# Half the mLSTM chunk-state updates move into the second-half conv phase through a DRAM scratch; last output-gate units rebuild their operand sums

A Trainium2 kernel in Tile, reviewed for correctness before it was run.

## The reference

~~~python
import jax, jax.numpy as jnp
from jax import lax
import numpy as np
D_MODEL = 1024
BATCH = 1
SEQ = 2048
DEPTH = 1
GRID_W = 64
CTX_LEN = 256
POOL_WIDTH = 512
POOL_WINDOWS = (2, 4, 8, 16)
POOL_GROUPS = len(POOL_WINDOWS)
POOL_GROUP_DIM = POOL_WIDTH // POOL_GROUPS
MLSTM_HEADS = 4
QK_HEAD_DIM = 64
V_HEAD_DIM = 128
QK_WIDTH = MLSTM_HEADS * QK_HEAD_DIM
MLSTM_WIDTH = MLSTM_HEADS * V_HEAD_DIM
N_GATES = 4 * MLSTM_HEADS
MIX_WIDTH = POOL_WIDTH + MLSTM_WIDTH
IN_WIDTH = POOL_WIDTH + 2 * QK_WIDTH + 2 * MLSTM_WIDTH + N_GATES
CONV_W = 3
CHUNK = 64
D_FF = -(-8 * D_MODEL // (3 * 256)) * 256
EPS = 1e-6
kernel_name = 'hybrid_pool_mlstm_dit_block'
def rmsnorm(x, g):
    xf = x.astype(jnp.float32)
    y = xf * lax.rsqrt(jnp.mean(xf * xf, axis=-1, keepdims=True) + EPS)
    return (y * g.astype(jnp.float32)).astype(x.dtype)
def modulate(h, shift, scale):
    return h * (1 + scale) + shift
def short_conv(u, w):
    pad = CONV_W // 2
    t = u.shape[1]
    up = jnp.pad(u, ((0, 0), (pad, pad), (0, 0)))
    return sum(w[j] * up[:, j:j + t] for j in range(CONV_W))
def pool_mixer(u, pool_w, pool_scale):
    length = u.shape[-2]
    pos = jnp.arange(length)
    uf = u.astype(jnp.float32)
    cs = jnp.cumsum(uf, axis=-2)
    cs = jnp.concatenate([jnp.zeros_like(cs[..., :1, :]), cs], axis=-2)
    outs = []
    for gi, win in enumerate(POOL_WINDOWS):
        lo = jnp.clip(pos - win // 2, 0, length - 1)
        hi = jnp.clip(pos + win // 2 - 1, 0, length - 1)
        sl = slice(gi * POOL_GROUP_DIM, (gi + 1) * POOL_GROUP_DIM)
        csg = cs[..., sl]
        s = jnp.take(csg, hi + 1, axis=-2) - jnp.take(csg, lo, axis=-2)
        cnt = (hi - lo + 1).astype(jnp.float32)[:, None]
        d = (s / cnt - uf[..., sl]).astype(u.dtype)
        outs.append(jnp.einsum('...lc,cd->...ld', d, pool_w[gi]))
    return jnp.concatenate(outs, axis=-1) * pool_scale
def mlstm_chunk_scan(q, k, v, i_pre, logf, state):
    bsz, nh, t, _ = q.shape
    dv = v.shape[-1]
    nc = t // CHUNK
    mask = jnp.tril(jnp.ones((CHUNK, CHUNK), dtype=bool))
    def to_chunks(a):
        a = a.reshape(a.shape[:2] + (nc, CHUNK) + a.shape[3:])
        return jnp.moveaxis(a, 2, 0)
    def step(carry, xs):
        c0, n0, m0 = carry
        qc, kc, vc, ic, fc = xs
        b = jnp.cumsum(fc, axis=-1)
        dmat = jnp.where(mask, b[..., :, None] - b[..., None, :] + ic[..., None, :], -jnp.inf)
        inter = b + m0[..., None]
        m = jnp.maximum(inter, jnp.max(dmat, axis=-1))
        s = jnp.einsum('bhjd,bhsd->bhjs', qc, kc) * jnp.exp(dmat - m[..., None])
        w_inter = jnp.exp(inter - m)
        num = jnp.einsum('bhjs,bhsv->bhjv', s, vc) + w_inter[..., None] * jnp.einsum('bhvd,bhjd->bhjv', c0, qc)
        den = jnp.sum(s, axis=-1) + w_inter * jnp.einsum('bhd,bhjd->bhj', n0, qc)
        h = num / jnp.maximum(jnp.abs(den), jnp.exp(-m))[..., None]
        bl = b[..., -1]
        wk = bl[..., None] - b + ic
        m_new = jnp.maximum(bl + m0, jnp.max(wk, axis=-1))
        decay = jnp.exp(bl + m0 - m_new)
        wk = jnp.exp(wk - m_new[..., None])
        c_new = decay[..., None, None] * c0 + jnp.einsum('bhs,bhsv,bhsd->bhvd', wk, vc, kc)
        n_new = decay[..., None] * n0 + jnp.einsum('bhs,bhsd->bhd', wk, kc)
        return (c_new, n_new, m_new), h
    xs = (to_chunks(q), to_chunks(k), to_chunks(v), to_chunks(i_pre), to_chunks(logf))
    state, hs = lax.scan(step, state, xs)
    hs = jnp.moveaxis(hs, 0, 2).reshape(bsz, nh, t, dv)
    return hs, state
def zero_state(bsz):
    return (jnp.zeros((bsz, MLSTM_HEADS, V_HEAD_DIM, QK_HEAD_DIM), jnp.float32),
            jnp.zeros((bsz, MLSTM_HEADS, QK_HEAD_DIM), jnp.float32),
            jnp.zeros((bsz, MLSTM_HEADS), jnp.float32))
def mlstm_bidir(q, k, v, gates, st_f, st_b):
    bsz, t, _ = gates.shape
    g = jnp.transpose(gates.astype(jnp.float32).reshape(bsz, t, 4, MLSTM_HEADS), (2, 0, 3, 1))
    i_f, i_b = g[0], g[1]
    lf_f, lf_b = jax.nn.log_sigmoid(g[2]), jax.nn.log_sigmoid(g[3])
    h_f, st_f = mlstm_chunk_scan(q, k, v, i_f, lf_f, st_f)
    fl = lambda a: jnp.flip(a, axis=2)
    h_b, st_b = mlstm_chunk_scan(fl(q), fl(k), fl(v), fl(i_b), fl(lf_b), st_b)
    return h_f + fl(h_b), st_f, st_b
def heads(a, d):
    bsz, t, _ = a.shape
    return jnp.transpose(a.reshape(bsz, t, MLSTM_HEADS, d), (0, 2, 1, 3)).astype(jnp.float32)
def project(h, w_in, conv_qk, gate_bias):
    p = h @ w_in
    o1 = POOL_WIDTH
    o2 = o1 + 2 * QK_WIDTH
    o3 = o2 + MLSTM_WIDTH
    o4 = o3 + MLSTM_WIDTH
    pool_in = p[..., :o1]
    qk = jax.nn.silu(short_conv(p[..., o1:o2], conv_qk))
    q = heads(qk[..., :QK_WIDTH], QK_HEAD_DIM) * (QK_HEAD_DIM ** -0.5)
    k = heads(qk[..., QK_WIDTH:], QK_HEAD_DIM)
    v = heads(p[..., o2:o3], V_HEAD_DIM)
    o = p[..., o3:o4]
    gates = p[..., o4:] + gate_bias
    return pool_in, q, k, v, o, gates
def mlstm_output(hm, o, head_norm):
    hn = hm * lax.rsqrt(jnp.mean(hm * hm, axis=-1, keepdims=True) + EPS)
    bsz, _, t, _ = hm.shape
    hn = jnp.transpose(hn, (0, 2, 1, 3)).reshape(bsz, t, MLSTM_WIDTH).astype(o.dtype)
    return hn * head_norm * jax.nn.sigmoid(o)
def swiglu(h, w_up, w_down):
    u = h @ w_up
    g, a = jnp.split(u, 2, axis=-1)
    return (jax.nn.silu(g) * a) @ w_down
def setup_inputs(seed: int = 0) -> dict:
    key = jax.random.key(seed)
    ks = jax.random.split(key, 20)
    f32 = jnp.float32
    nrm = lambda k, shape, s: jax.random.normal(k, shape, f32) * s
    gate_i = nrm(ks[7], (DEPTH, 2 * MLSTM_HEADS), 0.1)
    gate_f = 3.0 + 3.0 * jax.random.uniform(ks[8], (DEPTH, 2 * MLSTM_HEADS), f32)
    return {
        'x': nrm(ks[0], (BATCH, SEQ, D_MODEL), 1.0),
        'c': nrm(ks[1], (BATCH, D_MODEL), 1.0),
        'ctx': nrm(ks[2], (BATCH, CTX_LEN, D_MODEL), 1.0),
        'c_ctx': nrm(ks[3], (D_MODEL,), 1.0),
        'w_ada': nrm(ks[4], (DEPTH, D_MODEL, 6 * D_MODEL), D_MODEL ** -0.5),
        'b_ada': nrm(ks[5], (DEPTH, 6 * D_MODEL), 0.02),
        'norm1': 1.0 + nrm(ks[6], (DEPTH, D_MODEL), 0.02),
        'w_in': nrm(ks[9], (DEPTH, D_MODEL, IN_WIDTH), D_MODEL ** -0.5),
        'conv_qk': nrm(ks[10], (DEPTH, CONV_W, 2 * QK_WIDTH), CONV_W ** -0.5),
        'gate_bias': jnp.concatenate([gate_i, gate_f], axis=-1),
        'pool_w': nrm(ks[11], (DEPTH, POOL_GROUPS, POOL_GROUP_DIM, POOL_GROUP_DIM), POOL_GROUP_DIM ** -0.5),
        'pool_scale': 1.0 + nrm(ks[12], (DEPTH, POOL_WIDTH), 0.02),
        'head_norm': 1.0 + nrm(ks[13], (DEPTH, MLSTM_WIDTH), 0.02),
        'w_out': nrm(ks[14], (DEPTH, MIX_WIDTH, D_MODEL), MIX_WIDTH ** -0.5),
        'norm2': 1.0 + nrm(ks[15], (DEPTH, D_MODEL), 0.02),
        'w_up': nrm(ks[16], (DEPTH, D_MODEL, 2 * D_FF), D_MODEL ** -0.5),
        'w_down': nrm(ks[17], (DEPTH, D_FF, D_MODEL), D_FF ** -0.5),
        'norm_f': 1.0 + nrm(ks[18], (D_MODEL,), 0.02),
    }
def reference(x, c, ctx, c_ctx, w_ada, b_ada, norm1, w_in, conv_qk, gate_bias, pool_w,
              pool_scale, head_norm, w_out, norm2, w_up, w_down, norm_f):
    bsz, t, _ = x.shape
    rows = t // GRID_W
    xc = ctx
    for l in range(DEPTH):
        last = l == DEPTH - 1
        mod = (jax.nn.silu(c) @ w_ada[l] + b_ada[l])[:, None, :]
        sh1, sc1, g1, sh2, sc2, g2 = jnp.split(mod, 6, axis=-1)
        mod_c = jax.nn.silu(c_ctx) @ w_ada[l] + b_ada[l]
        csh1, csc1, cg1, csh2, csc2, cg2 = jnp.split(mod_c, 6, axis=-1)
        hx = modulate(rmsnorm(x, norm1[l]), sh1, sc1)
        hc = modulate(rmsnorm(xc, norm1[l]), csh1, csc1)
        px, qx, kx, vx, ox, gx = project(hx, w_in[l], conv_qk[l], gate_bias[l])
        pc, qc, kc, vc, oc, gc = project(hc, w_in[l], conv_qk[l], gate_bias[l])
        hc_m, st_f, st_b = mlstm_bidir(qc, kc, vc, gc, zero_state(bsz), zero_state(bsz))
        hx_m, _, _ = mlstm_bidir(qx, kx, vx, gx, st_f, st_b)
        pool_x = pool_mixer(px.reshape(bsz, rows, GRID_W, POOL_WIDTH), pool_w[l], pool_scale[l])
        pool_x = pool_x.reshape(bsz, t, POOL_WIDTH)
        mix_x = jnp.concatenate([pool_x, mlstm_output(hx_m, ox, head_norm[l])], axis=-1) @ w_out[l]
        x = x + g1 * mix_x
        x = x + g2 * swiglu(modulate(rmsnorm(x, norm2[l]), sh2, sc2), w_up[l], w_down[l])
        if not last:
            pool_c = pool_mixer(pc, pool_w[l], pool_scale[l])
            mix_c = jnp.concatenate([pool_c, mlstm_output(hc_m, oc, head_norm[l])], axis=-1) @ w_out[l]
            xc = xc + cg1 * mix_c
            xc = xc + cg2 * swiglu(modulate(rmsnorm(xc, norm2[l]), csh2, csc2), w_up[l], w_down[l])
    return rmsnorm(x, norm_f)
_drawn_inputs = setup_inputs
def setup_inputs(seed=0):
    import zlib
    import numpy as np
    out = dict(_drawn_inputs(seed))
    spreads = {}
    factors = {'ctx': 22.919,
     'c_ctx': 11.539,
     'norm1': 5.38,
     'pool_scale': 6.681,
     'head_norm': 64.0,
     'norm2': 14.811,
     'norm_f': 8.294}
    for name, (base, spread) in spreads.items():
        noise = np.random.default_rng([zlib.crc32(name.encode()), seed]).standard_normal(out[name].shape)
        drawn = base * np.exp(spread * noise) if base else spread * noise
        out[name] = __import__('jax').numpy.asarray(drawn.astype(out[name].dtype))
    for name, factor in factors.items():
        out[name] = (out[name] * factor).astype(out[name].dtype)
    return out
~~~

## The kernel before

This version passed the check below.

Parts that the change does not touch are left out, as marked.

~~~python
from contextlib import ExitStack
import concourse.bass as bass
import concourse.tile as tile
from concourse import mybir
from concourse.masks import make_identity
from concourse._compat import with_exitstack
F32 = mybir.dt.float32
F32R = mybir.dt.float32r
BF16 = mybir.dt.bfloat16
AF = mybir.ActivationFunctionType
ALU = mybir.AluOpType
PSUM = bass.MemoryType.PSUM
DRAM = bass.MemoryType.DRAM
EPS = 1e-6
BIG = 1e30
@with_exitstack
def tile_hybrid_block(ctx: ExitStack, tc: tile.TileContext, x, c, cx, c_ctx, w_ada, b_ada, norm1, w_in, conv_qk,
                      gate_bias, pool_w, pool_scale, head_norm, w_out, norm2, w_up, w_down, norm_f, out):
    nc = tc.nc
    P = 128
    T, D = x.shape[1], x.shape[2]
    TC = cx.shape[1]
    KD = D // P
    NB = T // 512
    NCH = T // P
    NCC = TC // P
    DFF = w_down.shape[1]
    NF = DFF // P
# ... lines 29 to 32 left out
    O_Q, O_K, O_V, O_O, O_G = 512, 768, 1024, 1536, 2048
    def pool(name, bufs=1, side="left"):
        return tc.tile_pool(name=name, bufs=bufs, side=side, reuse_waits="tile")
    def psum(name, bufs):
        return tc.tile_pool(name=name, bufs=bufs, space=PSUM, reuse_waits="tile")
    def r32(ap):
        return ap.bitcast(F32)
    base = ctx.enter_context(tc.tile_pool(name="base", bufs=1))
    cst = ExitStack()
    const = cst.enter_context(tc.tile_pool(name="const", bufs=1))
    dram = ctx.enter_context(tc.tile_pool(name="dram", bufs=1, space=DRAM))
    ident = const.tile([P, P], F32, name="ident")
    make_identity(nc, ident)
    ones = const.tile([P, P], F32, name="ones")
    nc.vector.memset(ones, 1.0)
    nhalf = base.tile([P, 8], F32, name="nhalf")
    nc.vector.memset(nhalf, -0.5)
    NV = 48 + 8 + 8 + 4 + 4 + 12
    vecs = const.tile([P, NV], F32, name="vecs")
    C_BADA, C_N1, C_N2, C_PS, C_HN, C_CV = 0, 48, 56, 64, 68, 72
    gbias = const.tile([P, 16], F32, name="gbias")
    scv = const.tile([P, 2, KD], F32, name="scv")
    sc4 = const.tile([P, KD, 4], F32R, name="sc4")
    scz = const.tile([P, KD, 4], F32, name="scz")
    nc.vector.memset(scz.rearrange("p k w -> p (k w)"), 0.0)
    keep = ExitStack()
    rwp = keep.enter_context(pool("rw", 3))
    vtp = keep.enter_context(pool("vt", 4))
    p1 = ExitStack()
    pfs = ExitStack()
    gps = pfs.enter_context(psum("gps", 1))
    tp = p1.enter_context(psum("tp", 3))
    mm = p1.enter_context(psum("mm", 4))
    ep = ExitStack()
    early = ep.enter_context(pool("early", 1, "right"))
    crow = early.tile([16, P], F32, name="crow")
    nc.sync.dma_start(crow[0:8], c.rearrange("o (k p) -> (o k) p", p=P))
    nc.sync.dma_start(crow[8:16], c_ctx.rearrange("(k p) -> k p", p=P))
    nc.scalar.activation(crow, crow, AF.Silu)
    pv = gps.tile([P, 512], F32, name="gps")
    nc.tensor.transpose(out=pv[:, :16], in_=crow, identity=ident[:16, :16])
    nc.vector.tensor_copy(scv.rearrange("p w k -> p (w k)"), pv[:, :16])
    scp = scv.rearrange("p w k -> p k w")
# ... lines 76 to 78 left out
    def small_vectors():
        rows = early.tile([P, P], F32, name="rows")
# ... lines 81 to 83 left out
        nc.scalar.dma_start(rows[C_CV:C_CV + 12], conv_qk.rearrange("j (k p) -> (j k) p", p=P))
        nc.scalar.dma_start(gbias, gate_bias.to_broadcast([P, 16]))
        pv = gps.tile([P, 512], F32, name="gps")
        nc.tensor.transpose(out=pv[:, :NV], in_=rows[:NV, :], identity=ident[:NV, :NV])
        nc.vector.tensor_copy(vecs, pv[:, :NV])
    A1 = const.tile([P, 2, KD], F32, name="A1")
    B1 = const.tile([P, 2, KD], F32, name="B1")
    A2 = const.tile([P, KD], F32, name="A2")
    B2 = const.tile([P, KD], F32, name="B2")
    s_q = dram.tile([256, T], F32, name="s_q")
    s_k = dram.tile([256, T], F32, name="s_k")
    s_kc = dram.tile([256, TC], F32, name="s_kc")
    s_v = dram.tile([T, 516], F32, name="s_v")
    s_vc = dram.tile([TC, 516], F32, name="s_vc")
    s_so = dram.tile([512, T], F32, name="s_so")
    s_pm = dram.tile([512, T], F32, name="s_pm")
    s_R = dram.tile([NCH, 2, 4, P], F32, name="s_R")
    s_W = dram.tile([NCH, 2, 4, P], F32, name="s_W")
    s_x1 = dram.tile([T, D], F32, name="s_x1")
    s_ha = dram.tile([2, P, 7, 4, 512], F32, name="s_ha")
    s_hc = dram.tile([P, 3, 2, 4, 512], F32, name="s_hc")
    s_hb = dram.tile([2, P, 7, 4, 512], F32, name="s_hb")
    s_act = dram.tile([7, NF // 2, P, 2, 512], F32, name="s_act")
    s_t = dram.tile([7, NF // 2, P, 512], F32, name="s_t")
    s_g = dram.tile([4, D], F32, name="s_g")
    s_w = dram.tile([6, 4, 2, P, 512], F32, name="s_w")
    s_e = dram.tile([NCH // 2, P, 512], F32, name="s_e")
    tokq = const.tile([P, 3, 2, 4, NCH], F32, name="tokq")
    wkc = const.tile([P, 2, 4, NCC], F32, name="wkc")
    decx = const.tile([P, 4, NCH], F32, name="decx")
    decc = const.tile([P, 4, NCC], F32, name="decc")
    m_fin = const.tile([1, 8], F32, name="m_fin")
    def rstd_of(sp, ss, n, ncol, pfx):
        ms = sp.tile([P, ncol], F32, name=pfx + "ms")
        nc.vector.tensor_scalar(ms, ss, 1.0 / n, EPS, op0=ALU.mult, op1=ALU.add)
        rs = sp.tile([P, ncol], F32, name=pfx + "rs")
        nc.gpsimd.tensor_tensor(rs, ms, nhalf[:, :ncol], op=ALU.pow)
        return rs
    def split(src, hi, lo, eng_hi, eng_lo):
        if eng_hi is nc.scalar:
            nc.scalar.copy(hi, src)
        else:
            eng_hi.tensor_copy(hi, src)
        eng_lo.tensor_tensor(lo, src, r32(hi), op=ALU.subtract)
    def gate_chain(sp, psp, GI, GF, PP, nch, is_ctx):
        doff = PP // 2
        pi = psp.tile([P, 512], F32, name="gps")
        nc.tensor.transpose(out=pi[:PP, 0:P], in_=GI, identity=ident)
        nc.tensor.transpose(out=pi[:PP, P:2 * P], in_=GF, identity=ident)
        gi = sp.tile([PP, P], F32, name="gi")
        gf = sp.tile([PP, P], F32, name="gf")
        nc.vector.tensor_copy(gi, pi[:PP, 0:P])
        nc.vector.tensor_copy(gf, pi[:PP, P:2 * P])
        ab = sp.tile([PP, P], F32, name="ab")
# ... lines 138 to 140 left out
        lf = sp.tile([PP, P], F32, name="lf")
        nc.vector.scalar_tensor_tensor(lf, gf, 0.0, ab, op0=ALU.min, op1=ALU.subtract)
        b = sp.tile([PP, P], F32, name="b")
        ml = sp.tile([PP, P], F32, name="ml")
# ... lines 145 to 150 left out
        lm = sp.tile([PP, 2], F32, name="lm")
# ... lines 152 to 157 left out
        pr = psp.tile([P, 512], F32, name="gps")
        nc.tensor.matmul(pr[0:1, 0:PP], lhsT=lm[:, 0:1], rhs=ident[:PP, :PP], start=True, stop=True)
        nc.tensor.matmul(pr[0:1, PP:2 * PP], lhsT=lm[:, 1:2], rhs=ident[:PP, :PP], start=True, stop=True)
        eb = sp.tile([1, 2, 4, nch + 1], F32, name="eb")
        em = sp.tile([1, 2, 4, nch + 1], F32, name="em")
        nc.vector.memset(eb, -BIG)
        if is_ctx:
            nc.vector.memset(em, 0.0)
        else:
# ... lines 167 to 173 left out
        ms = sp.tile([1, 2, 4, nch + 1], F32, name="mst")
        fl = "p d h c -> p (d h c)"
        nc.vector.tensor_tensor_scan(out=ms.rearrange(fl), data0=eb.rearrange(fl), data1=em.rearrange(fl),
                                     initial=0.0, op0=ALU.add, op1=ALU.max)
        if is_ctx:
            nc.vector.tensor_copy(m_fin.rearrange("p (d h) -> p d h", d=2), ms[:, :, :, nch])
        rw = sp.tile([1, 3, PP], F32, name="rw")
# ... lines 181 to 189 left out
        pc = psp.tile([P, 512], F32, name="gps")
        for q in range(2):
            nc.tensor.matmul(pc[:PP, q:q + 1], lhsT=rw[0:1, q, :], rhs=ones[0:1, 0:1], start=True, stop=True)
        nc.tensor.matmul(pc[:, P:P + PP], lhsT=ones[0:1, :], rhs=rw[0:1, 2, :], start=True, stop=True)
        cols = sp.tile([PP, 2], F32, name="gcols")
        nc.vector.tensor_copy(cols, pc[:PP, 0:2])
        dec = decc if is_ctx else decx
        for d in range(2):
            pp = slice(d * 64, d * 64 + 64)
# ... lines 199 to 201 left out
        m = sp.tile([PP, P], F32, name="m")
        nc.vector.scalar_tensor_tensor(m, b, cols[:, 0:1], ml, op0=ALU.add, op1=ALU.max)
        ci = sp.tile([PP, P], F32, name="ci")
        nc.vector.tensor_tensor(ci, gi, b, op=ALU.subtract)
        wk = sp.tile([PP, P], F32, name="wk")
        nc.scalar.activation(wk, ci, AF.Exp, bias=cols[:, 1:2])
        yield
        pt = psp.tile([P, 512], F32, name="gps")
        if is_ctx:
            nc.tensor.transpose(out=pt[:, 0:PP], in_=wk, identity=ident[:PP, :PP])
            for d in range(2):
                nc.vector.tensor_copy(wkc[:, d],
                                      pt[:, d * doff:d * doff + 4 * nch].rearrange("p (h c) -> p h c", c=nch))
            return
        R = sp.tile([PP, P], F32, name="R")
        nc.vector.tensor_tensor(R, b, m, op=ALU.subtract)
        W = sp.tile([PP, P], F32, name="W")
        nc.scalar.activation(W, R, AF.Exp, bias=cols[:, 0:1])
        gd = sp.tile([PP, P], F32, name="gd")
# ... lines 221 to 231 left out
    ORDER = [0, 1, 4, 3, 5, 2, 6]
    TH = T // 2
    small_done = []
    def load_rows(sm, xp, src, rows):
        xs = []
        ss = sm.tile([P, 2], F32, name="ss")
        for i, r in enumerate(rows):
            xt = xp.tile([P, D], F32, name="xt")
            nc.scalar.dma_start(xt, src[r * P:(r + 1) * P, :])
            jk = sm.tile([P, D], BF16, name="jk", bufs=1)
# ... lines 242 to 247 left out
    def turn(psp, name, xs, d0, d1, a, b):
        for k0 in range(0, KD, 2):
            pt = psp.tile([P, 512], F32, name=name)
# ... lines 251 to 269 left out
    gat = const.tile([P, NCH, 16], F32, name="gat")
# ... lines 271 to 275 left out
    wvh = wvp.tile([P, KD, 2, 264], F32R, name="wvh")
    wvl = wvp.tile([P, KD, 2, 264], F32R, name="wvl")
# ... lines 278 to 292 left out
    def v_tile():
        vst = sm.tile([P, 4, 129], F32, name="vst", bufs=2)
        nc.gpsimd.memset(vst[:, :, 128:129], 1.0)
        return vst
    def v_chunk(q, e, gdst, dst):
        vst = v_tile()
        for b in range(2):
            pv = mm.tile([P, 512], F32, name="mm")
# ... lines 301 to 303 left out
    cgat = sm.tile([P, NCC, 16], F32, name="cgat", bufs=1)
    qc = [qp.tile([P, KD, 2, P], F32R, name=n) for n in ("qh", "ql")]
    hbc = qp.tile([P, 7, 4, P], F32, name="hb")
    hbs = hbc[:, 0:6:5], hbc[:, 1:3]
    pvs = [[mm.tile([P, 512], F32, name="mm") for b in range(2)] for i in range(NCC)]
    with pool("adap", 4, "right") as ap_:
        xc, turned = None, None
        for g in range(4):
            ks = range(2 * g, 2 * g + 2)
            pm = tp.tile([P, 512], F32, name="tp")[0:4, :]
            for k in range(KD):
                wt = ap_.tile([P, 512], F32, name="wada", bufs=12)
# ... lines 316 to 320 left out
                else:
                    wh = ap_.tile([P, 512], F32R, name="adh", bufs=6)
                    wl = ap_.tile([P, 512], F32R, name="adl", bufs=6)
# ... lines 324 to 326 left out
                if g == 0 and k == 1:
                    small_vectors()
                    wgs = sm.tile([P, KD, 2, 8], F32, name="wgs", bufs=1)
# ... lines 330 to 336 left out
            st = xp.tile([P, D], F32, name="xt")
# ... lines 338 to 340 left out
            mrow = ap_.tile([4, 512], F32, name="mrow", bufs=2)
            nc.scalar.copy(mrow, pm)
            pt = gps.tile([P, 512], F32, name="gps")
            for m in range(4):
                nc.tensor.transpose(out=pt[:, 4 * m:4 * m + 4], in_=mrow[:, m * P:(m + 1) * P], identity=ident[0:4, 0:4])
            mod = ap_.tile([P, 4, 4], F32, name="mod", bufs=2)
# ... lines 347 to 378 left out
    BLK = {0: 0, 1: 1, 2: 5}
    def b_tile(j):
        n = {5: 2, 2: 5}.get(j, j)
        return (bpa if n < 3 else bpc if n == 5 else bpb).tile([P, 2, 4, 512], F32R, name=f"h{n}")
    def prep_pair(xs, p_):
        half, i = divmod(p_, 4)
        isl = slice(i * P, (i + 1) * P)
        hb = qp.tile([P, 7, 4, P], F32, name="hb")
        for _ in turn(tp, "tp", xs, hb[:, 0:6:5], hb[:, 1:3], A1[:, 0], B1[:, 0]):
            pass
        qs = [qp.tile([P, KD, 2, P], F32R, name=n) for n in ("qh", "ql")]
# ... lines 390 to 417 left out
    NP = NCH // 2
    with pool("ctxp", 1, "right") as cp:
        xs = load_rows(sm, xp, x, pair_rows(0))
        GI = cp.tile([P, 64], F32, name="cGI")
        GF = cp.tile([P, 64], F32, name="cGF")
# ... lines 423 to 428 left out
        for i in range(2):
            next(gates)
            st = rwp.tile([P, KD, P], F32, name="raw")
# ... lines 432 to 435 left out
            for kh in range(2):
                hi, lo = (vtp.tile([P, 4, P], F32R, name="vt") for _ in range(2))
                split(st[:, 4 * kh:4 * kh + 4], hi, lo, nc.scalar, nc.vector)
                ck.append((hi, lo))
            pk = mm.tile([P, 512], F32, name="mm")
# ... lines 441 to 446 left out
            pre = cp.tile([P, TC + 2], F32, name="cpre")
# ... lines 448 to 450 left out
            cy = cp.tile([P, TC], F32, name="cy")
# ... lines 452 to 455 left out
    onr = const.tile([P, P], F32R, name="onr")
    nc.vector.tensor_copy(onr, ones)
    def ada_acc(seg, n, sp, bufs):
        cs = slice(seg * D + n * 512, seg * D + (n + 1) * 512)
        acc = sp.tile([P, 544], F32, name="adacc")[:, 0:512]
        for k in range(KD):
            wt = sp.tile([P, 512], F32, name="adaw", bufs=bufs)
# ... lines 463 to 468 left out
        ah, al = (sp.tile([P, 512], F32R, name="adaw", bufs=bufs) for _ in range(2))
        split(acc, ah, al, nc.scalar, nc.vector)
        def finish(psp, pname, **kw):
            row = sp.tile([P, 544], F32, name="adacc")[0:1, 0:512]
            nc.sync.dma_start(row, b_ada[:, cs])
            ps = psp.tile([P, 512], F32, name=pname, **kw)
# ... lines 475 to 480 left out
    def load_B(src, j, stp, name, bufs=3):
# ... lines 482 to 488 left out
        for k in range(4):
            st = stp.tile([P, 512], F32, name=name if isinstance(name, str) else name[k % 2], bufs=bufs)
# ... lines 491 to 493 left out
    for p_ in range(NP):
# ... lines 495 to 506 left out
        if p_ == NP - 2:
            load_B(s_ha[0], 2, vtp, "vt", 4)
    pn.close()
    bpb = pB.enter_context(pool("hBb", 1, "right"))
    def operands(raws, wp, early=2, keep_=None, kept=None):
        SUMS = (4, 3, 5, 2)
        if kept is not None:
            def fetch(i):
                if i in SUMS:
                    ops = [wp[0].tile([P, 4, P], F32R, name=n, bufs=5) for n in ("wh", "wl")]
                    for e, t in enumerate(ops):
                        with tc.issue_after(raw_last[0].ins):
                            nc.sync.dma_start(r32(t.rearrange("p k c -> p (k c)")), kept[SUMS.index(i), e])
                    return tuple(ops)
                src = raws[0][:, 4 * i:4 * i + 4] if i < 2 else raws[1]
                if i < early:
                    hi, lo = (vtp.tile([P, 4, P], F32R, name="vt") for _ in range(2))
                else:
                    hi = wp[0].tile([P, 4, P], F32R, name="wh", bufs=5)
                    lo = wp[0].tile([P, 4, P], F32R, name="wl", bufs=5)
                split(src, hi, lo, nc.scalar, nc.vector)
                return hi, lo
            return fetch
        A11, A12, A21, A22 = (raws[i][:, 4 * j:4 * j + 4] for i in range(2) for j in range(2))
        mem = {}
        def wsum(a, b, op):
            t = wp[0].tile([P, 4, P], F32, name="ws", bufs=3)
            nc.vector.tensor_tensor(t, a, b, op=op)
            return t
        def make(i):
# ... lines 537 to 542 left out
            if i < early:
                hi, lo = (vtp.tile([P, 4, P], F32R, name="vt") for _ in range(2))
            else:
                hi = wp[0].tile([P, 4, P], F32R, name="wh", bufs=5)
                lo = wp[0].tile([P, 4, P], F32R, name="wl", bufs=5)
            split(src, hi, lo, nc.scalar, nc.vector)
            if keep_ is not None and i in SUMS:
                for e, t in enumerate((hi, lo)):
                    nc.sync.dma_start(keep_[SUMS.index(i), e], r32(t.rearrange("p k c -> p (k c)")))
            return hi, lo
        return make
    hook, mm_last = [None], [None]
    def product(ps, A, B, first):
        ah, al = A
        for k in range(4):
            st, kw = first and k == 0, dict(skip_group_check=not first)
            nc.tensor.matmul(ps, lhsT=ah[:, k], rhs=B[:, 0, k], start=st, stop=False, **kw)
            nc.tensor.matmul(ps, lhsT=ah[:, k], rhs=B[:, 1, k], start=False, stop=False, **kw)
            mm_last[0] = nc.tensor.matmul(ps, lhsT=al[:, k], rhs=B[:, 0, k], start=False, stop=(k == 3), **kw)
            if k == 1 and hook[0]:
                hook[0]()
    def unit(A, psp, tmp, sink):
        pa = psp.tile([P, 512], F32, name="pa")
        pb = psp.tile([P, 512], F32, name="pb", bufs=1)
        pg = psp.tile([P, 512], F32, name="pg")
        B = Btile
        product(pa, A[0], B[0], True)
        p1_ = tmp.tile([P, 512], F32, name="p1")
        nc.scalar.copy(p1_, pa)
        yield
        product(pb, A[1], B[1], True)
        sink(0, 0, pb, p1_)
        yield
        product(pa, A[4], B[2], False)
        u2 = tmp.tile([P, 512], F32, name="u2")
        nc.scalar.copy(u2, pa)
        yield
        product(pg, A[3], B[3], True)
        p5 = tmp.tile([P, 512], F32, name="p5")
        nc.scalar.copy(p5, pg)
        yield
        product(pa, A[5], B[4], False)
# ... lines 585 to 593 left out
    def load_raws(srcs, other=None, kept=False):
        raws = []
        for src in srcs:
            if other is not None and raws:
                st = other.tile([P, KD, P], F32, name="rawx")
            else:
                st = rwp.tile([P, KD, P], F32, name="raw")
            if kept and raws:
                st, src = st[:, 0:4], src[4 * P:]
            with tc.issue_after(n_last.ins):
                raw_last[0] = nc.sync.dma_start(st, src.rearrange("(k p) c -> p k c", p=P))
            raws.append(st)
        return raws
    def run_units(units, psp, wp, tmp, fetch, bg=None):
        for n, (srcs, sink, after, w, half) in enumerate(units):
            if half:
                make = operands(load_raws(srcs, kept=True), [wp], kept=s_w[w])
            else:
                make = operands(load_raws(srcs), [wp], keep_=s_w[w])
            A = {}
            for j, i in enumerate(ORDER):
                A[i] = make(i)
                if n == 0 and Btile[j] is None:
                    fetch(j)
            for j, _ in enumerate(unit(A, psp, tmp, sink)):
                if bg and (n, j) in bg:
                    bg.pop((n, j))()
            after()
    pf = ExitStack()
    wp = pf.enter_context(pool("wp", 1))
    tmp = pf.enter_context(pool("tmp", 1))
    p1.close()
    p1 = ExitStack()
    pu_ = p1.enter_context(psum("pup", 2))
    tpp = ExitStack()
    tp = tpp.enter_context(psum("tp1", 2))
    edge = const.tile([P, 4, 2], F32, name="edge")
    def in_cols(c0):
        return [w_in[:, c0 + r * P:c0 + (r + 1) * P] for r in range(2)]
    def conv_unit(bp, half, i0):
        pre = [bp.tile([P, TH + 3], F32, name=f"pre{r}") for r in range(2)]
        for r in range(2):
            if half == 0:
                nc.gpsimd.memset(pre[r][:, 1:2], 0.0)
            else:
                nc.gpsimd.tensor_copy(pre[r][:, 0:2], edge[:, i0 + r])
                nc.gpsimd.memset(pre[r][:, TH + 2:TH + 3], 0.0)
        def sink(r, n, ps, sb):
            o = pre[r][:, 2 + n * 512:2 + (n + 1) * 512]
            if sb is None:
                nc.scalar.copy(o, ps)
            else:
                nc.vector.tensor_tensor(o, ps, sb, op=ALU.add)
        def after():
            for r in (0, 1):
                i = i0 + r
                rows = (s_q, s_k)[i // 2][i % 2 * P:(i % 2 + 1) * P]
                y = bp.tile([P, TH + 1], F32, name="y", bufs=2)
                if half == 0:
# ... lines 653 to 657 left out
                nc.sync.dma_start(rows[:, t0:t0 + n], y[:, :n])
        return in_cols(O_Q + i0 * P), sink, after, i0 // 2, half
    def pool_units(bp):
        for _ in range(3):
            bp.tile([P, 512], F32, name="pd", bufs=3)
        icnt = bp.tile([P, 4, 2, 8], F32, name="icnt")
# ... lines 664 to 669 left out
        pw = bp.tile([P, 4, P], F32, name="pw")
        nc.sync.dma_start(pw, pool_w.rearrange("g c d -> c g d"))
        pu = [bp.tile([P, 8, 80], F32, name=f"pu{i}") for i in range(2)]
# ... lines 673 to 675 left out
        def pool_mm(g, b, d):
            pq = tp.tile([P, 512], F32, name="tp")
            nc.tensor.matmul(pq, lhsT=pw[:, g], rhs=d, start=True, stop=True)
            nc.scalar.activation(d, pq, AF.Copy, scale=vecs[:, C_PS + g:C_PS + g + 1])
            nc.scalar.dma_start(s_pm[g * P:(g + 1) * P, b * 512:(b + 1) * 512], d)
        def sink_of(g0, half):
            def sink(r, n, ps, sb):
                g, b = g0 + r, 2 * half + n
                while len(todo) >= 2:
                    pool_mm(*todo.pop(0))
                u = pu[cnt[0] % 2]
                cnt[0] += 1
                uu = u[:, :, 8:72]
                ps = ps.rearrange("p (r t) -> p r t", t=64)
                if sb is None:
                    nc.scalar.copy(uu, ps)
                else:
                    nc.vector.tensor_tensor(uu, ps, sb.rearrange("p (r t) -> p r t", t=64), op=ALU.add)
                cur, n = u, 80
                for l in range(g + 1):
                    s = 1 << l
                    nxt = bp.tile([P, 8, 80], F32, name="pacc", bufs=2)
# ... lines 698 to 701 left out
                d = bp.tile([P, 512], F32, name="pd", bufs=3)
                dv = d.rearrange("p (r t) -> p r t", t=64)
                for e, o, w in ((0, 0, hw), (1, 65 - hw, hw - 1)):
                    if w:
                        c_ = cur[:, :, 8 - hw + o:8 - hw + o + w]
                        nc.vector.tensor_tensor(c_, c_, icnt[:, g, e, 0:w][:, None, :].to_broadcast([P, 8, w]),
                                                op=ALU.mult)
                nc.vector.scalar_tensor_tensor(dv, cur[:, :, 8 - hw:72 - hw], 1.0 / (2 * hw), uu, op0=ALU.mult,
                                               op1=ALU.subtract)
                todo.append((g, b, d))
            return sink
        def after():
            pass
        def flush():
            while todo:
                pool_mm(*todo.pop(0))
        return lambda half: [(in_cols(0), sink_of(0, half), after, 2, half),
                             (in_cols(256), sink_of(2, half), flush if half else after, 3, half)]
    last_act, copies = [None], []
    def o_unit(tmp, half, i0):
        def sink(r, n, ps, so):
            b, i = 2 * half + n, i0 + r
            if so is None:
                so = tmp.tile([P, 512], F32, name="p1")
# ... lines 726 to 729 left out
            nc.scalar.dma_start(s_so[i * P:(i + 1) * P, b * 512:(b + 1) * 512], so)
        return in_cols(O_O + i0 * P), sink, lambda: None, 4 + i0 // 2, half
    for half in range(2):
        if half:
            Btile = [None] * 7
        def fetch(j):
            if ORDER[j] < 3:
                load_B(s_hc, j, None, None)
            else:
                load_B(s_ha[half], j, wp, "hst")
        if half == 0:
            padr = ExitStack()
            adr = padr.enter_context(pool("adr2", 1))
            fins = []
            def acc(seg, n):
                return lambda: fins.append(ada_acc(seg, n, adr, 5))
            def fin():
                fins.pop()(tp, "tp")
            with pool("cvp", 1) as bp:
                run_units([conv_unit(bp, half, i0) for i0 in (2, 0)], pu_, wp, tmp, fetch, {(1, 0): acc(3, 0)})
            with pool("gp", 1) as gp:
                GI = gp.tile([P, P], F32, name="GI")
                GF = gp.tile([P, P], F32, name="GF")
# ... lines 753 to 757 left out
                nc.gpsimd.affine_select(out=mask[:, 1], in_=mask[:, 1], pattern=[[-1, P]], compare_op=ALU.is_ge, fill=-BIG, base=0,
                                        channel_multiplier=1)
                gates = gate_chain(gp, gps, GI, GF, P, NCH, False)
                step = lambda: next(gates, None)
                run_units([o_unit(tmp, half, i0) for i0 in (0, 2)], pu_, wp, tmp, fetch,
                          {(0, 0): step, (0, 2): fin, (0, 3): acc(3, 1), (0, 4): step, (1, 0): step, (1, 2): fin,
                           (1, 3): acc(4, 0), (1, 4): step})
            plp = ExitStack()
            plu = pool_units(plp.enter_context(pool("plp", 1)))
            run_units(plu(0), pu_, wp, tmp, fetch, {(0, 3): fin, (0, 4): acc(4, 1), (1, 5): fin})
        else:
            run_units(plu(1), pu_, wp, tmp, fetch, {(0, 3): acc(2, 0), (1, 3): fin, (1, 4): acc(2, 1)})
            plp.close()
            rxp = pf.enter_context(pool("rx", 1, "right"))
            with pool("cvp", 1) as bp:
                run_units([conv_unit(bp, half, i0) for i0 in (2, 0)], pu_, wp, tmp, fetch, {(0, 3): fin})
            padr.close()
    tpp.close()
    def dma_kv(kp, sk, sv, cc, bufs, vp=None):
        kT = kp.tile([P, 2, P], F32, name="kT", bufs=bufs)
        nc.sync.dma_start(kT, sk[:, cc * P:(cc + 1) * P].rearrange("(t p) c -> p t c", p=P))
        vt = vp.tile([P, 4, 129], F32, name="vta", bufs=2) if vp else vtp.tile([P, 4, 129], F32, name="vt")
        nc.sync.dma_start(vt.rearrange("p h v -> p (h v)"), sv[cc * P:(cc + 1) * P, :])
        return kT, vt
    pst = p1.enter_context(psum("pst", 1))
    pj = ExitStack()
    kvp = pj.enter_context(pool("kvp", 1))
    SC = kvp.tile([P, NCC, 4, 129], F32, name="SC")
    bp = pj.enter_context(pool("pja", 1))
    tmps = (tmp, bp)
    seq = [(True, cc) for cc in range(NCC)] + [(False, cc) for i in range(NCH // 2) for cc in (i, NCH - 1 - i)]
    todo_kv, loaded = list(seq), []
    def load_ahead():
        if todo_kv:
            is_ctx, cc = todo_kv.pop(0)
            src = (s_kc, s_vc) if is_ctx else (s_k, s_v)
            kp = bp if not is_ctx and len(todo_kv) < 12 and len(todo_kv) % 4 < 2 else kvp
            loaded.append(dma_kv(kp, *src, cc, 2, kvp if is_ctx or cc in (0, NCH - 1) else None))
# ... lines 796 to 799 left out
    nc.vector.scalar_tensor_tensor(A2, A2, 1.0, vecs[:, C_N2:C_N2 + 8], op0=ALU.add, op1=ALU.mult)
    uns = [o_unit(tmps[u], 1, 2 * u) for u in range(2)]
    makes = [operands(load_raws(u[0], o, True), [wp], early=0, kept=s_w[u[3]]) for u, o in zip(uns, (None, rxp))]
    As = [{}, {}]
    steps = [unit(As[u], pu_, tmps[u], uns[u][1]) for u in range(2)]
    TA, TB = (0, 1, 2, 3, 13, 14, 15), (4, 5, 6, 9, 10, 11, 12)
    sta = bpa.tile([P, 7, 4, 129], F32, name="h0")
    stb = bpa.tile([P, 7, 4, 129], F32, name="h1")
    misc = bpc.tile([P, 4096], F32, name="h5")
    stc = misc[:, 0:1032].rearrange("p (c h v) -> p c h v", c=2, h=4)
    qbd = [misc[:, 1032 + 512 * i:1544 + 512 * i].rearrange("p (t h c) -> p t h c", t=2, h=2) for i in range(2)]
    hms = [misc[:, 2056 + 512 * i:2568 + 512 * i].rearrange("p (h v) -> p h v", h=4) for i in range(3)]
    def ST(k):
        return sta[:, TA.index(k)] if k in TA else stb[:, TB.index(k)] if k in TB else stc[:, k - 7]
    n_kw = [0]
    def delta_a(kT, wk, is_ctx):
        pk = pu_.tile([P, 512], F32, name="pb", bufs=1) if n_kw[0] % 2 else gps.tile([P, 512], F32, name="gps")
        for p_ in range(2):
            nc.tensor.transpose(out=pk[:, p_ * P:(p_ + 1) * P], in_=kT[:, p_, :], identity=ident)
        n_kw[0] += 1
        kw = (kvp if is_ctx or n_kw[0] % 2 else bp).tile([P, 4, 2, 64], F32, name="kw")
        nc.vector.tensor_tensor(kw, pk[:, 0:256].rearrange("p (h d) -> p h d", h=4)[:, :, None, :].to_broadcast([P, 4, 2, 64]),
                                wk.rearrange("p d h -> p h d")[:, :, :, None].to_broadcast([P, 4, 2, 64]), op=ALU.mult)
        return kw
    def delta_b(kw, vt, dsts):
        for p_ in range(2):
            pd = pst.tile([P, 512], F32, name="pd", bufs=2)
            for hh in range(2):
                h = 2 * p_ + hh
                nc.tensor.matmul(pd[:, hh * 129:hh * 129 + 129], lhsT=kw[:, h].rearrange("p d c -> p (d c)"),
                                 rhs=vt[:, h, :], start=True, stop=True)
            for d in range(2):
                if dsts[d] is not None:
                    o = dsts[d][:, 2 * p_:2 * p_ + 2, :].rearrange("p h v -> p (h v)")
                    copies.append(nc.scalar.copy(o, pd[d * 64:d * 64 + 64, 0:258]))
    def scan_step(k):
        a, b = ST(k), ST(k + 1)
        for h in range(4):
            nc.vector.scalar_tensor_tensor(b[:, h], a[:, h], decx[:, h, k:k + 1], b[:, h], op0=ALU.mult, op1=ALU.add)
    wot = [None] * 4
    def load_wo(j, wop=None):
# ... lines 841 to 843 left out
        g1r = wop.tile([P, 2, 512], F32, name="big")[:, 0] if wop else bp.tile([P, 512], F32, name="g1r")
        nc.scalar.dma_start(g1r, s_g[0:1, ns].to_broadcast([P, 512]))
        for kk in range(4):
            k = 4 * kh + kk
            if wop:
                if kk % 2 == 0:
                    st2 = wop.tile([P, 2, 512], F32, name="big")
                    nc.scalar.dma_start(st2, w_out[k * P:(k + 2) * P, ns].rearrange("(e p) c -> p e c", e=2))
                st = st2[:, kk % 2]
            else:
                st = bp.tile([P, 512], F32, name="wos", bufs=2)
# ... lines 855 to 861 left out
    def ctx_scan():
        for k in range(1, NCC):
            o = ST(0) if k == NCC - 1 else SC[:, k]
            for h in range(4):
                nc.vector.scalar_tensor_tensor(o[:, h], SC[:, k - 1, h], decc[:, h, k:k + 1], SC[:, k, h],
                                               op0=ALU.mult, op1=ALU.add)
    half_done = []
    def chunk_step():
        started = bool(seq)
        if seq:
            is_ctx, cc = seq.pop(0)
            kT, vt = loaded.pop(0)
            load_ahead()
            kw = delta_a(kT, wkc[:, :, :, cc] if is_ctx else tokq[:, 1, :, :, cc], is_ctx)
            half_done.append((is_ctx, cc, kw, vt))
        if len(half_done) > (1 if started else 0):
            is_ctx, cc, kw, vt = half_done.pop(0)
            if is_ctx:
                delta_b(kw, vt, [SC[0:64, cc], SC[64:128, NCC - 1 - cc]])
                if cc == NCC - 1:
                    ctx_scan()
            else:
                delta_b(kw, vt, [ST(cc + 1)[0:64] if cc + 1 < NCH else None, ST(NCH - cc)[64:128] if cc > 0 else None])
                if cc >= NCH // 2:
                    scan_step(NCH - 1 - cc)
    hook[0] = chunk_step
    for j, i in enumerate(ORDER):
        for u in range(2):
            for i_ in {4: (4, 3), 3: ()}.get(i, (i,)):
                As[u][i_] = makes[u](i_)
        for u in range(2):
            next(steps[u])
            hook[0]()
    hook[0] = None
    while seq or half_done:
        chunk_step()
    for t in qbd:
# ... lines 899 to 912 left out
    pmb = pms.enter_context(tc.tile_pool(name="pmb", bufs=2, space=PSUM, side="right", reuse_waits="tile"))
# ... lines 914 to 917 left out
    class Banks:
        def tile(self, shape, dt, name):
            n_pm[0] += 1
            return (pma if n_pm[0] % 3 == 0 else pmb).tile(shape, dt, name=name)
    pmp = Banks()
    ml_last = [None, None]
    def ml_a(n, cc):
# ... lines 925 to 927 left out
        qd = ld2.tile([P, 4, P], F32, name="qd")
# ... lines 929 to 933 left out
        X = rwp.tile([P, 2, 4, P], F32, name="raw")
        nc.sync.dma_start(X.rearrange("p d h j -> p (d h j)"),
                          s_R[cc:cc + 1].rearrange("o d h j -> o (d h j)").to_broadcast([P, 8 * P]))
        wb = ld2.tile([P, 4, P], F32, name="wb")
# ... lines 938 to 940 left out
        pqk = pqp.tile([P, 512], F32, name="pqk")
# ... lines 942 to 953 left out
    def ml_b(n, cc, ops):
        X, wb, vt = ops
        hm = hms[n % 3]
        hf = m2.tile([P, 4, P], F32, name="hf", bufs=1)
        rr = m2.tile([P, 2, 4], F32, name="rr")
        pt = po.tile([P, 4, 512], F32, name="po")
# ... lines 960 to 977 left out
        s4 = m2.tile([P, 4], F32, name="s4")
# ... lines 979 to 987 left out
    def prep(cc, hm):
        csl = slice(cc * P, (cc + 1) * P)
        so = ld2.tile([P, 4, P], F32, name="so")
        with tc.issue_after(copies[-4].ins):
            nc.scalar.dma_start(so, s_so[:, csl].rearrange("(h p) c -> p h c", p=P))
        pm = ld2.tile([P, 4, P], F32, name="pmx")
        with tc.issue_after(copies[-4].ins):
            nc.scalar.dma_start(pm, s_pm[:, csl].rearrange("(h p) c -> p h c", p=P))
        xt = xl.tile([P, D], F32, name="big")
        with tc.issue_after(copies[-4].ins):
            nc.scalar.dma_start(xt, x[csl, :])
        mh = wk2.tile([P, 8, P], F32R, name="mh")
        mlo = wk2.tile([P, 8, P], F32R, name="mlo")
        split(pm, mh[:, 0:4], mlo[:, 0:4], nc.scalar, nc.vector if cc == order[0] else nc.gpsimd)
        ptr = pmp.tile([P, 512], F32, name="pm")
# ... lines 1003 to 1009 left out
    def proj(n_, cc, ops, norm):
        xt, mh, mlo = ops
        csl = slice(cc * P, (cc + 1) * P)
        for n in range(2):
            ns = slice(n * 512, (n + 1) * 512)
            pt = pmp.tile([P, 512], F32, name="pm")
# ... lines 1016 to 1024 left out
        s1 = wk2.tile([P, 1], F32, name="s1")
        jk = wk2.tile([P, D], BF16, name="jk", bufs=1)
        nc.scalar.activation(jk, xt, AF.Square, accum_out=s1)
        rs1 = rstd_of(wk2, s1, D, 1, "x")
        xs = xt if n_ < NCH - 1 else rwp.tile([P, D], F32, name="raw")
# ... lines 1030 to 1032 left out
    def second_norm(pair, xs):
        hb = wk2.tile([P, 7, 4, P], F32, name="hb", bufs=1)
# ... lines 1035 to 1041 left out
    A_, H_, M_, X_ = {0: ml_a(0, order[0])}, {}, {}, {}
# ... lines 1043 to 1074 left out
    def last_norm(pair, xs):
# ... lines 1076 to 1078 left out
        d1 = xl.tile([P, 2, 4, P], F32, name="big")
# ... lines 1080 to 1083 left out
        def diff(a, b):
            t = adr.tile([P, 4, P], F32, name="adaw", bufs=4)
# ... lines 1086 to 1093 left out
    NM = NF // 2
    with ExitStack() as pr:
# ... lines 1096 to 1103 left out
        def small(a, b, op):
            t = adr.tile([P, 512], F32, name="adaw", bufs=4)
# ... lines 1106 to 1117 left out
        def w_sums(m):
            w1, w2 = (xl.tile([P, D], F32, name="big") for _ in range(2))
# ... lines 1120 to 1123 left out
            for n in (lo, hi):
                g2r = adr.tile([P, 544], F32, name="adacc")[:, 0:512]
# ... lines 1126 to 1137 left out
        for half in range(2):
# ... lines 1139 to 1141 left out
            for ff in range(NF):
# ... lines 1143 to 1146 left out
                A = A0 if first else {}
# ... lines 1148 to 1152 left out
                g = [tmp.tile([P, 512], F32, name=f"g{n}", bufs=2) for n in range(2)]
                a1 = tmp.tile([P, 512], F32, name="a1")
# ... lines 1155 to 1182 left out
    with ExitStack() as pr:
# ... lines 1184 to 1188 left out
        def a_load(i, m):
            t = rap.tile([P, 2, 512], F32, name="ra", bufs=6)
            nc.sync.dma_start(t, s_act[i, m])
            return t
        def w_load(i, m):
            t = rap.tile([P, 512], F32, name="rwt", bufs=5)
            nc.sync.dma_start(t, s_t[i, m])
            return t
        def op_split(src):
            t = opp.tile([P, 2, 512], F32R, name="op", bufs=8)
            split(src, t[:, 0], t[:, 1], nc.scalar, nc.vector)
            return t
        def w_split(src):
            t = opp.tile([P, 2, 512], F32R, name="ow", bufs=NM + 2)
# ... lines 1203 to 1212 left out
        O = [acp.tile([P, 2, D], F32, name=f"o{u}") for u in range(4)]
        nfr = acp.tile([P, D], F32, name="nfr")
        sqe = acp.tile([P, 8], F32, name="sqe")
        sqo = acp.tile([P, 8], F32, name="sqo")
        def half_rows():
            return acp.tile([P, 2, 512], F32, name="hr", bufs=6)
# ... lines 1219 to 1222 left out
        def square(src, dst):
            jk = acp.tile([P, 512], BF16, name="fjk")
# ... lines 1225 to 1235 left out
        def put(i, p_, ps):
# ... lines 1237 to 1258 left out
            else:
                o = O[u][:, j]
                nc.vector.tensor_tensor(ol, ps, ol, op=ALU.add)
                s1 = acp.tile([P, 2], F32, name="fs1", bufs=2)
# ... lines 1263 to 1268 left out
        def even_done(i, u):
# ... lines 1270 to 1278 left out
            s2 = acp.tile([P, 2], F32, name="fs2", bufs=2)
# ... lines 1280 to 1288 left out
        def one(i):
            ps = [pdn.tile([P, 512], F32, name="pdn") for _ in range(8)]
# ... lines 1291 to 1304 left out
        def last(i):
            ps = [pdn.tile([P, 512], F32, name="pdn") for _ in range(8)]
            W, late = [], []
            def a_half(m, r):
                t = rap.tile([P, 2, 512], F32, name="ra", bufs=6)[:, 0]
# ... lines 1310 to 1335 left out
_INS = ['x', 'c', 'ctx', 'c_ctx', 'w_ada', 'b_ada', 'norm1', 'w_in', 'conv_qk', 'gate_bias', 'pool_w', 'pool_scale',
        'head_norm', 'w_out', 'norm2', 'w_up', 'w_down', 'norm_f']
_OUTS = [((1, 2048, 1024), 'float32')]
def kernel(**inputs):
# ... lines 1340 to 1346 left out
    for name in _INS:
        a = _np.ascontiguousarray(inputs[name])
        arrays[f"in_{name}_dram"] = a
        args.append(nc.dram_tensor(f"in_{name}_dram", a.shape, _mybir.dt.from_np(a.dtype), kind="ExternalInput").ap())
    for i, (shape, dtype) in enumerate(_OUTS):
        dt = _mybir.dt.from_np(_np.dtype(dtype))
        args.append(nc.dram_tensor(f"out_{i}_dram", shape, dt, kind="ExternalOutput").ap())
# ... lines 1354 to 1359 left out
~~~

## The change

The joint phase at the end of the projections interleaves chunk-state updates with the last two output-gate units, and its hooks are crowded. The change computes the state updates of chunks 0 to 6 earlier, as background steps of the second-half conv units, and parks them in a DRAM scratch `s_d`. In the joint phase DMAs place those updates in their state slots, so only chunks 7 to 15 are still computed there. The output-gate units stop saving and reloading their operand sums through `s_w` and rebuild them from the raw weights.

~~~diff
--- before.py
+++ after.py
@@ -105,10 +105,12 @@
     s_hb = dram.tile([2, P, 7, 4, 512], F32, name="s_hb")
     s_act = dram.tile([7, NF // 2, P, 2, 512], F32, name="s_act")
     s_t = dram.tile([7, NF // 2, P, 512], F32, name="s_t")
     s_g = dram.tile([4, D], F32, name="s_g")
-    s_w = dram.tile([6, 4, 2, P, 512], F32, name="s_w")
+    s_w = dram.tile([4, 4, 2, P, 512], F32, name="s_w")
     s_e = dram.tile([NCH // 2, P, 512], F32, name="s_e")
+    NE = NCH // 2 - 1
+    s_d = dram.tile([NE, P, 516], F32, name="s_d")
     tokq = const.tile([P, 3, 2, 4, NCH], F32, name="tokq")
     wkc = const.tile([P, 2, 4, NCC], F32, name="wkc")
     decx = const.tile([P, 4, NCH], F32, name="decx")
     decc = const.tile([P, 4, NCC], F32, name="decc")
@@ -608,9 +610,9 @@
         for n, (srcs, sink, after, w, half) in enumerate(units):
             if half:
                 make = operands(load_raws(srcs, kept=True), [wp], kept=s_w[w])
             else:
-                make = operands(load_raws(srcs), [wp], keep_=s_w[w])
+                make = operands(load_raws(srcs), [wp], keep_=s_w[w] if w < 4 else None)
             A = {}
             for j, i in enumerate(ORDER):
                 A[i] = make(i)
                 if n == 0 and Btile[j] is None:
@@ -728,8 +730,48 @@
                 ps = so
             last_act[0] = nc.scalar.activation(so, ps, AF.Sigmoid)
             nc.scalar.dma_start(s_so[i * P:(i + 1) * P, b * 512:(b + 1) * 512], so)
         return in_cols(O_O + i0 * P), sink, lambda: None, 4 + i0 // 2, half
+    def early_states(room):
+        todo_e, got, begun = list(range(NE)), [], []
+        def load():
+            if todo_e:
+                cc = todo_e.pop(0)
+                kT = room[:, cc % 4]
+                nc.sync.dma_start(kT, s_k[:, cc * P:(cc + 1) * P].rearrange("(t p) c -> p t c", p=P))
+                vt = wp.tile([P, 4, 129], F32, name="hst", bufs=3)
+                nc.sync.dma_start(vt.rearrange("p h v -> p (h v)"), s_v[cc * P:(cc + 1) * P, :])
+                got.append((cc, kT, vt))
+        def estep():
+            new = None
+            if got:
+                cc, kT, vt = got.pop(0)
+                pk = gps.tile([P, 512], F32, name="gps")
+                for p_ in range(2):
+                    nc.tensor.transpose(out=pk[:, p_ * P:(p_ + 1) * P], in_=kT[:, p_, :], identity=ident)
+                kw = wp.tile([P, 4, 2, 64], F32, name="ws", bufs=3)
+                nc.vector.tensor_tensor(
+                    kw, pk[:, 0:256].rearrange("p (h d) -> p h d", h=4)[:, :, None, :].to_broadcast([P, 4, 2, 64]),
+                    tokq[:, 1, :, :, cc].rearrange("p d h -> p h d")[:, :, :, None].to_broadcast([P, 4, 2, 64]),
+                    op=ALU.mult)
+                new = (cc, kw, vt)
+            if begun:
+                cc, kw, vt = begun.pop(0)
+                pds = [tp.tile([P, 512], F32, name="tp") for _ in range(2)]
+                for h in range(4):
+                    hh = h % 2 * 129
+                    nc.tensor.matmul(pds[h // 2][:, hh:hh + 129], lhsT=kw[:, h].rearrange("p d c -> p (d c)"),
+                                     rhs=vt[:, h, :], start=True, stop=True)
+                dt = vtp.tile([P, 4, 129], F32, name="vt").rearrange("p h v -> p (h v)")
+                for p_ in range(2):
+                    nc.scalar.copy(dt[:, 258 * p_:258 * p_ + 258], pds[p_][:, 0:258])
+                nc.sync.dma_start(s_d[cc], dt)
+            if new:
+                begun.append(new)
+            load()
+        for _ in range(2):
+            load()
+        return estep
     for half in range(2):
         if half:
             Btile = [None] * 7
         def fetch(j):
@@ -769,9 +811,12 @@
             run_units(plu(1), pu_, wp, tmp, fetch, {(0, 3): acc(2, 0), (1, 3): fin, (1, 4): acc(2, 1)})
             plp.close()
             rxp = pf.enter_context(pool("rx", 1, "right"))
             with pool("cvp", 1) as bp:
-                run_units([conv_unit(bp, half, i0) for i0 in (2, 0)], pu_, wp, tmp, fetch, {(0, 3): fin})
+                estep = early_states(rxp.tile([P, 4, 2, P], F32, name="rawx"))
+                bg = {(n, j): estep for n, js in enumerate(((0, 2, 4, 6), (0, 2, 4, 5))) for j in js}
+                bg[0, 3] = fin
+                run_units([conv_unit(bp, half, i0) for i0 in (2, 0)], pu_, wp, tmp, fetch, bg)
             padr.close()
     tpp.close()
     def dma_kv(kp, sk, sv, cc, bufs, vp=None):
         kT = kp.tile([P, 2, P], F32, name="kT", bufs=bufs)
@@ -784,23 +829,29 @@
     kvp = pj.enter_context(pool("kvp", 1))
     SC = kvp.tile([P, NCC, 4, 129], F32, name="SC")
     bp = pj.enter_context(pool("pja", 1))
     tmps = (tmp, bp)
-    seq = [(True, cc) for cc in range(NCC)] + [(False, cc) for i in range(NCH // 2) for cc in (i, NCH - 1 - i)]
+    seq = [(True, cc) for cc in range(NCC)] + [(False, cc) for cc in range(NCH - 1, NCH // 2, -1)]
+    seq += [(False, NE), (False, NCH // 2)]
     todo_kv, loaded = list(seq), []
     def load_ahead():
         if todo_kv:
             is_ctx, cc = todo_kv.pop(0)
             src = (s_kc, s_vc) if is_ctx else (s_k, s_v)
-            kp = bp if not is_ctx and len(todo_kv) < 12 and len(todo_kv) % 4 < 2 else kvp
-            loaded.append(dma_kv(kp, *src, cc, 2, kvp if is_ctx or cc in (0, NCH - 1) else None))
+            kp = bp if not is_ctx and len(todo_kv) < 5 and len(todo_kv) % 4 < 2 else kvp
+            loaded.append(dma_kv(kp, *src, cc, 2, kvp if is_ctx or cc >= NCH - 2 else None))
+            e = NCH - 1 - cc
+            if not is_ctx and e < NE:
+                nc.sync.dma_start(ST(e + 1)[0:64].rearrange("p h v -> p (h v)"), s_d[e, 0:64])
+                if e:
+                    nc.sync.dma_start(ST(NCH - e)[64:128].rearrange("p h v -> p (h v)"), s_d[e, 64:128])
     for _ in range(2):
         load_ahead()
     nc.sync.dma_start(B2, s_g[1].rearrange("(k p) -> p k", p=P))
     nc.sync.dma_start(A2, s_g[2].rearrange("(k p) -> p k", p=P))
     nc.vector.scalar_tensor_tensor(A2, A2, 1.0, vecs[:, C_N2:C_N2 + 8], op0=ALU.add, op1=ALU.mult)
     uns = [o_unit(tmps[u], 1, 2 * u) for u in range(2)]
-    makes = [operands(load_raws(u[0], o, True), [wp], early=0, kept=s_w[u[3]]) for u, o in zip(uns, (None, rxp))]
+    makes = [operands(load_raws(u[0], o), [wp], early=0) for u, o in zip(uns, (None, rxp))]
     As = [{}, {}]
     steps = [unit(As[u], pu_, tmps[u], uns[u][1]) for u in range(2)]
     TA, TB = (0, 1, 2, 3, 13, 14, 15), (4, 5, 6, 9, 10, 11, 12)
     sta = bpa.tile([P, 7, 4, 129], F32, name="h0")
~~~

## The check

The check is the build for the chip, then a run in the instruction-level simulator with its race detector on. The run must end, and the outputs must be finite and agree with the reference within bounds. The ways it can end:

A. it passes
B. a data race: two accesses to the same memory (SBUF, PSUM or DRAM) that nothing orders, a PSUM bank conflict among them
C. a semaphore race: a wait that different increments can meet, or an increment or clear that is not ordered with a wait and can change what the wait sees
D. deadlock or hang: instructions wait on each other for ever, whether the build finds the cycle, the simulator stops, or the run times out
E. NaN or inf turns up in an output or on the way
F. wrong values: finite, but they differ from the reference by more than the check allows
G. a read of memory that was never written or still holds another tile's data, or an access out of bounds
H. the build refuses the kernel: no space, an operand or instruction that the hardware rules do not allow, or a check of the builder such as low-precision accumulation
I. the chip stops the program with an error

## The review, before the run

**Step counts.** `unit` yields at least seven times, because the joint loop calls `next(steps[u])` seven times with no default. Keys up to `(0, 6)` and `(1, 5)` therefore fire. That gives eight `estep` calls for `NE` = 7 chunks: the first only begins, calls 2 to 7 begin one chunk and finish another, and the eighth finishes chunk 6. All of `s_d[0..6]` is written.

**Inputs of the early steps.** Chunk 6 ends at column 895 of `s_k`. The first-half conv should leave only column 1023 to the second half, judging by the widths of `pre`, `y` and the two-column `edge`. So chunks 0 to 6 are final, and chunk 7 is rightly left out. `tokq` comes from `gate_chain`, whose pool closed in half 0. `s_v` is complete. All are Tile-tracked.

**Slots in the conv phase.**
- `room[:, cc % 4]`: at most three live.
- `hst`: three live (one begun, two loaded) of 3. `fetch` no longer uses it, since `Btile` is already filled.
- `ws`: two live `kw` of 3. The conv units use `kept`, so they make no sums.
- `vt`, in code order: four operands of unit 0, `dt` 0–2, four operands of unit 1, `dt` 3–6. Unit 1's last operand waits for the store of `dt` 2, which needs nothing from unit 1. `dt` 3 waits for unit 1's first product. There is no cycle.
- `tp`: two banks for `pds`. `fin` takes one between steps and returns it.

**PSUM.** Each `pds` bank takes two single-matmul groups in disjoint columns, as `delta_b` does. The Trainium skill's "PSUM — Partial Sum Buffer" page says a starting matmul clears status bits, not data, so the first 129 columns survive.

**State coverage.** The new `seq` is ctx 0, 1, then 15…9, 7, 8. Forward halves: `ST(1..7)` from `s_d`, `ST(8)` from chunk 7, `ST(9..15)` from chunks 8–14. Backward halves: `ST(1..8)` from chunks 15–8, `ST(9)` from chunk 7, `ST(10..15)` from `s_d` with e = 6…1. Every half is written once. `scan_step(0..7)` still runs in order, and `ST(8)` has both halves when chunk 8 finishes. The two `load_ahead` calls before `sta` exists are both ctx, so `ST` is not touched there.

**Least trusted: slots of `sta`, `stb` and `misc`.** They reuse the slots of B operands 0, 1 and 2. The DMA to `ST(1)` is traced in the first hook, inside unit 0's first product, before the last read of B 0. `ST(4)` (`stb`) is traced in hook 4, while B 1 is read until hook 7's product ends. `ST(7)` (`misc`) is traced in hook 7, while B 2 is read through hook 11's product.

In strict code order this would lock up. `kT` of chunk 11 sits behind the `ST(4)` DMA, and chunk 7's `pd` banks wait for copies into `ST(7)`. Tile may schedule other ready work first, and the B reads depend on none of these tiles. For unit 1's B 1 product, `pb` needs chunk 12's `kw`, whose predecessor is freed by chunk 14's matmuls, and those drain into `sta`. For its B 2 product, the operands need only `ws`, `wh` and `wl`. No cycle closes. The old `ctx_scan` write to `ST(0)` was already traced before the final B 0 reads.

**Rebuilt sums.** `ws` has 3 slots for two interleaved units. `{4: (4, 3), 3: ()}` frees unit 0's first sum before unit 1 needs its second, giving a peak of three. This relies on a free pool rather than rotation, which Tile has. Raws take 3 `raw` plus `rawx`, and `rawx` follows `room` at the same size.

**Other joint-phase buffers.** `vta` holds four tiles in sequence over 2 slots, as before. `vt` peaks at 4 of 4. `kT` alternates safely. `s_w` with 4 entries covers w = 0–3, and w ≥ 4 passes `None`.

**Space.** `hst` grows from 512 to 516 floats, about 96 bytes per partition over three slots. The total is not visible, so a small risk of no space remains.

**Numerics.** The state updates use the same products and pass through fp32 storage. The rebuilt sums use the same splits.

Chances: A 86%, B 2%, C 1%, D 4%, E 0.5%, F 1.5%, G 1%, H 3.5%, I 0.5%.

Forecast: A

## The result

The version passed the check. It also gave the right result on a Trainium2 chip.

## Which parts matter

Each of these was run through the same check:

- the change without its part at lines 794 to 802 (from `kp = bp if not is_ctx and len(todo_kv) < 12 and len(todo_kv) % 4 < 2 e`) of the kernel before: was refused by the build ("IndexError: index 4 for dimension 0 is out of range [0, 4) for [4, 4, 2, 128, 512]. Note bass does not support negative indexing. /   line 1401, in kernel: tile_hybrid_block(tc, *args) /   line 848, in tile_hybrid_block: makes = [operands(load_raws(u[0], o, True), [wp], early=0, kept=s_w[u[3]]) for u, o in zip(uns, (None, rxp))]")

## Why

**What the runs decide.** The full change passed the check and gave the right result on the chip. One part was run missing: with the old `load_ahead` and `makes` lines kept, the build stopped at `kept=s_w[u[3]]` with "index 4 for dimension 0 is out of range [0, 4)". `o_unit` returns `4 + i0 // 2`, so w is 4 or 5, and `s_w` now has four rows. The smaller `s_w` and the rebuilt operands in `operands(load_raws(u[0], o), [wp], early=0)` are therefore one edit. That build stopped on the index, so it tests neither the state DMAs nor the chunk order.

**Slots of the states.** This is the part that the review trusted least. `sta`, `stb` and `misc` take the slots of B operands 0, 1 and 2. There are two hook calls per product, one at `if k == 1 and hook[0]` and one after each `next(steps[u])`.

In code order, call 4 traces the `ST(4)` DMA, the first write of `stb`. Call 5 traces `kT` of chunk 11. Call 7, in the middle of unit 1's second product, traces that chunk's transposes. The last matmuls of that product, the final readers of B 1, come after them.

The `ST(4)` DMA waits for those matmuls. If the sync queue and the tensor engine both kept code order, `kT` would wait behind the DMA, the transposes for `kT`, and the matmuls behind the transposes. Two of these links are order alone: `kT` does not need `ST(4)`, and the matmuls do not need the transposes. Tile may reorder ready work, and the pass shows that it found an order. Which one it chose is not shown. The `ST(7)` DMA of call 7 stands in the same way to B 2, which is read through the product holding call 11.

**Coverage of the states.** `s_d` supplies forward slots 1 to 7 and backward slots 10 to 15. Chunks 15 to 7 supply forward 8 to 15 and backward 1 to 9. `seq += [(False, NE), (False, NCH // 2)]` puts chunk 7 before chunk 8, so `ST(8)` has both halves when chunk 8 triggers `scan_step(7)`. With the two swapped, that step would be traced before the forward half of `ST(8)` was written (not run).

**Count of early steps.** A step begins one chunk and then finishes the chunk begun by the step before it, so seven chunks need eight calls. The `js` lists give four per unit. One key fewer would leave `s_d[6]` unwritten and later read (not run).

**Readiness of `s_k`.** `NE = NCH // 2 - 1` stops at chunk 6, whose last column is 895. The width `TH + 1` of `y` and the tile `edge` suggest that column 1023 is stored only in the second half. If so, a load of chunk 7 traced before the second-half `after()` of the k unit would read that column before it is written. The k unit comes first in `(2, 0)`, and with the present steps an eighth chunk would be loaded at `(1, 2)`, after that store, but it would need a ninth call (not run; the store bounds are left out).

**Shared slots.** In unit 0 the early steps allocate `dt` 0 to 2 after that unit's four `vt` operands. The last `vt` operand of unit 1 then needs the slot of `dt` 2, which its store to `s_d` frees without needing unit 1. `room` and the later `rawx` both hold 1024 floats, and the transposes of the early chunks are the last reads of `room`.

**Not settled.** The lines that form the sums in `make` are left out, so the claim that three `ws` slots are enough rests on the pass. So do the space budget and the numeric margin.

## On a chip

The result states that this version gave the right result on a Trainium2 chip, so for that run nothing in the change stays open. What is shown does not say how many runs or which inputs were used. The Trainium skill's PSUM page says collisions come from two engines overlapping in time in one bank and quadrant, so the chip run covers only the timings that occurred in it; for unordered accesses the evidence is the simulator's race detector.

## The review in hindsight

The forecast was right. The step that decided it was numbering the hook calls against the products. That placed the DMAs to `ST(1)`, `ST(4)` and `ST(7)` before the last reads of B 0, B 1 and B 2. The review conceded that "In strict code order this would lock up" and then closed the suspicion on dependences of data and slots: the B reads need none of the new tiles, the `pb` bank they wait for is freed through chunks 12 and 14, and Tile may move ready work. The eight-call count and the table of state halves were also worked out with numbers and hold.

Two lines were asserted rather than worked out. "`kT` alternates safely" does not describe the code: with `len(todo_kv) < 5 and len(todo_kv) % 4 < 2`, only chunks 11, 7 and 8 take `kT` from `bp`, and the other eight loads use `kvp`. Two slots in each pool still suffice. The `ws` peak of three leans on lines that are left out, which the review could have said.

It checked that `s_w` rows 0 to 3 were enough. The run with a part left out showed the other side of that: the old `makes` line cannot index row 4.

## What to carry to other kernels

When work moves to an earlier phase through a scratch buffer, list every destination half and name its one writer, and count the begin and finish calls against the number of items. When a new DMA first writes a tile that reuses an operand's slot, place it in code order against that operand's last read. If it comes first, check that the last read does not depend, by data or by a slot it needs, on anything produced from that tile. Where the queues keep code order, check also that nothing queued behind the DMA is needed before that read. When a scratch tensor shrinks, find every index into it: here one old indexing line was enough for the build to refuse the kernel.
